# Earlier low-part split of the third expert tile, ahead of the last round of half-score top-16 on the Vector engine

A Trainium2 kernel in raw Bass, reviewed for correctness before it was run.

## The reference

~~~python
import math
import jax, jax.numpy as jnp
from jax import lax
import numpy as np
D_MODEL = 1024
BATCH = 1
SEQ = 512
DEPTH = 2
HEAD_DIM = 64
N_Q_HEADS = 16
N_KV_HEADS = 4
Q_PER_KV = N_Q_HEADS // N_KV_HEADS
WINDOW = 128
BLOCK = 128
ROPE_THETA = 10000.0
ATTN_Q_W = N_Q_HEADS * HEAD_DIM
ATTN_KV_W = N_KV_HEADS * HEAD_DIM
CONV_DIM = D_MODEL
CONV_WIDTH = 31
IN_COLS = ATTN_Q_W + 2 * ATTN_KV_W + 2 * CONV_DIM + 2 * D_MODEL
N_KEYS = 128
N_EXPERTS = N_KEYS * N_KEYS
N_RET_HEADS = 8
D_KEY = 256
HALF_KEY = D_KEY // 2
TOPK_HALF = 16
TOPK = 16
PEER_CHUNK = 128
EPS = 1e-6
NEG_INF = -1e30
kernel_name = "hybrid_swa_conformer_peer_adaln"
def rms_norm(x, g):
    xf = x.astype(jnp.float32)
    y = xf * lax.rsqrt(jnp.mean(xf * xf, axis=-1, keepdims=True) + EPS)
    return (y * g.astype(jnp.float32)).astype(x.dtype)
def layer_norm(x, g, b):
    xf = x.astype(jnp.float32)
    mu = jnp.mean(xf, axis=-1, keepdims=True)
    var = jnp.mean(jnp.square(xf - mu), axis=-1, keepdims=True)
    y = (xf - mu) * lax.rsqrt(var + EPS)
    return (y * g.astype(jnp.float32) + b.astype(jnp.float32)).astype(x.dtype)
def rope_tables(positions):
    inv = ROPE_THETA ** (-jnp.arange(0, HEAD_DIM, 2, dtype=jnp.float32) / HEAD_DIM)
    ang = positions.astype(jnp.float32)[..., None] * inv
    return jnp.cos(ang)[:, :, None, :], jnp.sin(ang)[:, :, None, :]
def apply_rope(t, cos, sin):
    t1, t2 = jnp.split(t.astype(jnp.float32), 2, axis=-1)
    return jnp.concatenate([t1 * cos - t2 * sin, t2 * cos + t1 * sin], axis=-1).astype(t.dtype)
def sliding_window_attention(q, k, v, sinks):
    B, S = q.shape[0], q.shape[1]
    nb = S // BLOCK
    qb = q.reshape(B, nb, BLOCK, N_KV_HEADS, Q_PER_KV, HEAD_DIM)
    def band(t):
        tb = t.reshape(B, nb, BLOCK, N_KV_HEADS, HEAD_DIM)
        prev = jnp.concatenate([jnp.zeros_like(tb[:, :1]), tb[:, :-1]], axis=1)
        return jnp.concatenate([prev, tb], axis=2)
    kb, vb = band(k), band(v)
    s = jnp.einsum('bnqgrd,bnkgd->bngrqk', qb, kb).astype(jnp.float32) * (HEAD_DIM ** -0.5)
    qi = jnp.arange(BLOCK)[:, None]
    kj = jnp.arange(2 * BLOCK)[None, :]
    diff = qi + BLOCK - kj
    in_window = (diff >= 0) & (diff < WINDOW)
    key_abs = jnp.arange(nb)[:, None, None] * BLOCK + kj[None] - BLOCK
    mask = in_window[None] & (key_abs >= 0)
    s = jnp.where(mask[None, :, None, None], s, NEG_INF)
    sink = sinks.astype(jnp.float32).reshape(N_KV_HEADS, Q_PER_KV)[None, None, :, :, None, None]
    m = jnp.maximum(jnp.max(s, axis=-1, keepdims=True), sink)
    p = jnp.exp(s - m)
    p = p / (jnp.sum(p, axis=-1, keepdims=True) + jnp.exp(sink - m))
    o = jnp.einsum('bngrqk,bnkgd->bnqgrd', p.astype(vb.dtype), vb)
    return o.reshape(B, S, N_Q_HEADS * HEAD_DIM)
def causal_depthwise_conv(u, w, b):
    y = lax.conv_general_dilated(u, w[:, None, :].astype(u.dtype), window_strides=(1,),
                                 padding=[(CONV_WIDTH - 1, 0)],
                                 dimension_numbers=('NWC', 'WIO', 'NWC'),
                                 feature_group_count=u.shape[-1])
    return y + b.astype(u.dtype)
def hybrid_mixer(h, cos, sin, w_in, q_norm_g, k_norm_g, sinks, w_o_attn,
                 conv_w, conv_b, conv_ln_g, conv_ln_b, w_o_conv, w_out):
    B, S, _ = h.shape
    z = h @ w_in
    cuts = [ATTN_Q_W, ATTN_Q_W + ATTN_KV_W, ATTN_Q_W + 2 * ATTN_KV_W,
            ATTN_Q_W + 2 * ATTN_KV_W + 2 * CONV_DIM]
    q, k, v, glu, gates = jnp.split(z, cuts, axis=-1)
    q = apply_rope(rms_norm(q.reshape(B, S, N_Q_HEADS, HEAD_DIM), q_norm_g), cos, sin)
    k = apply_rope(rms_norm(k.reshape(B, S, N_KV_HEADS, HEAD_DIM), k_norm_g), cos, sin)
    v = v.reshape(B, S, N_KV_HEADS, HEAD_DIM)
    attn = sliding_window_attention(q, k, v, sinks) @ w_o_attn
    ga, gb = jnp.split(glu, 2, axis=-1)
    u = ga * jax.nn.sigmoid(gb)
    u = causal_depthwise_conv(u, conv_w, conv_b)
    u = jax.nn.silu(layer_norm(u, conv_ln_g, conv_ln_b))
    conv = u @ w_o_conv
    g_attn, g_conv = jnp.split(gates, 2, axis=-1)
    merged = jax.nn.sigmoid(g_attn) * attn + jax.nn.sigmoid(g_conv) * conv
    return merged @ w_out
def peer(h, w_query, sub_keys, u_tab, v_tab):
    B, S, D = h.shape
    T = B * S
    xt = h.reshape(T, D)
    q = (xt @ w_query).reshape(T, N_RET_HEADS, 2, HALF_KEY)
    s = jnp.einsum('thpd,hpnd->thpn', q, sub_keys).astype(jnp.float32)
    s_half, i_half = lax.top_k(s, TOPK_HALF)
    cand_s = (s_half[:, :, 0, :, None] + s_half[:, :, 1, None, :]).reshape(T, N_RET_HEADS, TOPK_HALF * TOPK_HALF)
    cand_i = (i_half[:, :, 0, :, None] * N_KEYS + i_half[:, :, 1, None, :]).reshape(T, N_RET_HEADS, TOPK_HALF * TOPK_HALF)
    top_s, pos = lax.top_k(cand_s, TOPK)
    ids = jnp.take_along_axis(cand_i, pos, axis=-1)
    gates = jax.nn.softmax(top_s, axis=-1)
    def chunk(args):
        xc, idc, gc = args
        a = jax.nn.gelu(jnp.einsum('chkd,cd->chk', u_tab[idc], xc).astype(jnp.float32), approximate=False)
        coef = (gc * a).astype(xc.dtype)
        return jnp.einsum('chk,chkd->cd', coef, v_tab[idc])
    nc = T // PEER_CHUNK
    y = lax.map(chunk, (xt.reshape(nc, PEER_CHUNK, D),
                        ids.reshape(nc, PEER_CHUNK, N_RET_HEADS, TOPK),
                        gates.reshape(nc, PEER_CHUNK, N_RET_HEADS, TOPK)))
    return y.reshape(B, S, D)
def setup_inputs(seed: int = 0) -> dict:
    key = jax.random.key(seed)
    ks = jax.random.split(key, 24)
    f32 = jnp.float32
    D = D_MODEL
    def nrm(k, shape, scale):
        return jax.random.normal(k, shape, f32) * scale
    x = jax.random.normal(ks[0], (BATCH, SEQ, D), f32)
    c = jax.random.normal(ks[1], (BATCH, D), f32)
    offset = jax.random.randint(ks[2], (BATCH, 1), 0, 1024, dtype=jnp.int32)
    positions = (jnp.arange(SEQ, dtype=jnp.int32)[None, :] + offset).astype(jnp.int32)
    return {
        "x": x,
        "c": c,
        "positions": positions,
        "ada_w": nrm(ks[3], (DEPTH, D, 6 * D), 0.5 * D ** -0.5),
        "ada_b": nrm(ks[4], (DEPTH, 6 * D), 0.01),
        "norm_mix_g": 1.0 + nrm(ks[5], (DEPTH, D), 0.05),
        "w_in": nrm(ks[6], (DEPTH, D, IN_COLS), D ** -0.5),
        "q_norm_g": 1.0 + nrm(ks[7], (DEPTH, HEAD_DIM), 0.05),
        "k_norm_g": 1.0 + nrm(ks[8], (DEPTH, HEAD_DIM), 0.05),
        "attn_sinks": nrm(ks[9], (DEPTH, N_Q_HEADS), 0.5),
        "w_o_attn": nrm(ks[10], (DEPTH, ATTN_Q_W, D), ATTN_Q_W ** -0.5),
        "conv_w": nrm(ks[11], (DEPTH, CONV_WIDTH, CONV_DIM), CONV_WIDTH ** -0.5),
        "conv_b": nrm(ks[12], (DEPTH, CONV_DIM), 0.01),
        "conv_ln_g": 1.0 + nrm(ks[13], (DEPTH, CONV_DIM), 0.05),
        "conv_ln_b": nrm(ks[14], (DEPTH, CONV_DIM), 0.01),
        "w_o_conv": nrm(ks[15], (DEPTH, CONV_DIM, D), CONV_DIM ** -0.5),
        "w_out": nrm(ks[16], (DEPTH, D, D), D ** -0.5),
        "norm_ffn_g": 1.0 + nrm(ks[17], (DEPTH, D), 0.05),
        "peer_w_query": nrm(ks[18], (DEPTH, D, N_RET_HEADS * D_KEY), D ** -0.5),
        "peer_sub_keys": nrm(ks[19], (DEPTH, N_RET_HEADS, 2, N_KEYS, HALF_KEY), HALF_KEY ** -0.5),
        "peer_u": nrm(ks[20], (DEPTH, N_EXPERTS, D), D ** -0.5),
        "peer_v": nrm(ks[21], (DEPTH, N_EXPERTS, D), 0.5),
    }
def reference(x, c, positions, ada_w, ada_b, norm_mix_g, w_in, q_norm_g, k_norm_g, attn_sinks,
              w_o_attn, conv_w, conv_b, conv_ln_g, conv_ln_b, w_o_conv, w_out, norm_ffn_g,
              peer_w_query, peer_sub_keys, peer_u, peer_v):
    cos, sin = rope_tables(positions)
    c_act = jax.nn.silu(c)
    for l in range(DEPTH):
        mod = c_act @ ada_w[l] + ada_b[l]
        sh1, sc1, g1, sh2, sc2, g2 = [m[:, None, :] for m in jnp.split(mod, 6, axis=-1)]
        h = rms_norm(x, norm_mix_g[l]) * (1.0 + sc1) + sh1
        x = x + g1 * hybrid_mixer(h, cos, sin, w_in[l], q_norm_g[l], k_norm_g[l], attn_sinks[l],
                                  w_o_attn[l], conv_w[l], conv_b[l], conv_ln_g[l], conv_ln_b[l],
                                  w_o_conv[l], w_out[l])
        h = rms_norm(x, norm_ffn_g[l]) * (1.0 + sc2) + sh2
        x = x + g2 * peer(h, peer_w_query[l], peer_sub_keys[l], peer_u[l], peer_v[l])
    return x
_drawn_inputs = setup_inputs
def setup_inputs(seed=0):
    import zlib
    import numpy as np
    out = dict(_drawn_inputs(seed))
    spreads = {}
    factors = {'ada_b': 3.225,
     'norm_mix_g': 3.809,
     'q_norm_g': 8.0,
     'k_norm_g': 8.0,
     'attn_sinks': 8.0,
     'conv_b': 8.0,
     'conv_ln_g': 3.986,
     'conv_ln_b': 8.0}
    for name, (base, spread) in spreads.items():
        noise = np.random.default_rng([zlib.crc32(name.encode()), seed]).standard_normal(out[name].shape)
        drawn = base * np.exp(spread * noise) if base else spread * noise
        out[name] = __import__('jax').numpy.asarray(drawn.astype(out[name].dtype))
    for name, factor in factors.items():
        out[name] = (out[name] * factor).astype(out[name].dtype)
    return out
~~~

## The kernel before

This version passed the check below.

Parts that the change does not touch are left out, as marked.

~~~python
from contextlib import ExitStack
import numpy as np
import concourse.bass as bass
from concourse import mybir
F32 = mybir.dt.float32
F32R = mybir.dt.float32r
F16 = mybir.dt.float16
U32 = mybir.dt.uint32
I32 = mybir.dt.int32
ALU = mybir.AluOpType
ACT = mybir.ActivationFunctionType
AX = mybir.AxisListType.X
P = 128
DEPTH, D, T = 2, 1024, 512
C = D // P
HEAD, NKV, R = 64, 4, 4
NB = T // P
TAPS = 31
PAD = TAPS - 1
NKEYS = 128
RH, TOPK = 8, 16
EPS = 1e-6
LOWEST = -3.0e38
EARLY = 2
FIRST_GATES = 4
ND = T - P
NBD = NB - 1
GROUP = 8
GROUPS = ND // GROUP
U_ROUTE = 28
U_POOL = 2
LOW_EVERY = 3000
C_FIRST, C_TILES = 33, 85
HALF = 64
HALF_GROUPS = HALF // GROUP
STORED = ND // HALF - 2
NS = STORED * HALF
PARTS = 16
STORE_TILES = 12
PART = NKEYS // PARTS
EXP_TILE = 27
SLOTS = 4
ADA_ALL = 6 * C
ADA_1 = 2 * C
ADA_2 = 6 * C
LN_STEPS = 2 * C
PAIRS = ((0, 3, TOPK), (3, TOPK, 4))
CAND = sum((a1 - a0) * b for a0, a1, b in PAIRS)
ROW4 = PAIRS[1][0] * TOPK // 4 - PAIRS[1][0]
DOTS_FIRST, DOTS_BY_GROUP = 4, 114
GATE_UP = 32768.0
TOP_STEPS = RH * 45 + NB * 64 + 5
I_K, I_V, I_Q = 2 * EARLY, 2 * EARLY + 2, 2 * EARLY + 4
I_GLU = I_Q + C - 2 * EARLY
I_AG = 28
I_AO = I_AG + FIRST_GATES
I_AP = I_AO + FIRST_GATES
I_CG = 44
I_CP = I_CG + 2 * FIRST_GATES
I_OUT = 60
I_QRY = 68
I_U = 84
I_W = I_U + NKEYS
NT = I_W + NKEYS
NE = I_W
O_GN = 0
O_CW = O_GN + 2 * C
O_CB = O_CW + C * TAPS
O_LG = O_CB + C
O_LB = O_LG + C
O_QG = O_LB + C
O_KG = O_QG + 1
O_SK = O_KG + 1
O_AB = O_SK + NKV * R
O_UB = O_AB + 6 * C
O_VB = O_UB + 1
PL = O_VB + 1
UNITS = NB * NKV
EARLY_TAPS = (0, 0, 0, 0, 5, 4, 3, 2, 2, 2, 2, 3, 3, 3, 3, 3)
UNIT_TAPS = (7, 7, 7, 6) + (8,) * (UNITS - 4)
GATE_TAPS = 7
ADDED = {5: (1, 2, 3, 4), 6: (5,)}
MIDDLE_LOADS = {54: (0, 1), 56: (2, 3), 58: (4, 5, 6), 60: (7, 8, 9, 10), 62: (11, 12, 13, 14),
                64: (15, 16, 17, 18), 66: (19, 20, 21, 22), 67: (23,), 69: (24, 25, 26), 71: (27,),
                76: (28,), 78: (29,), 80: (30,), 82: (31,)}
MIDDLE_USES = {53: (0, 1, 2), 55: (3, 4, 5, 6), 57: (7, 8, 9, 10), 59: (11, 12, 13, 14),
               60: (15, 16), 61: (17, 18), 62: (19, 20), 63: (21, 22), 64: (23,),
               70: (24,), 72: (25,), 74: (26,), 76: (27,), 78: (28,), 80: (29,), 82: (30,), 84: (31,)}
def gate_tile(c):
    return 2 * c if c < EARLY else I_GLU + 2 * c
def unit(u):
    p, n, pair = u // (2 * NB), u // 2 % NB, u % 2
    return n, p, pair
def own(n):
    return P if n == 0 else 0
def dots_by(g):
    sides, between = min(g, HALF_GROUPS) + max(0, g - (STORED + 1) * HALF_GROUPS), min(max(0, g - HALF_GROUPS), STORED * HALF_GROUPS)
    whole = 28 * HALF_GROUPS * 2 + 22 * STORED * HALF_GROUPS
    return DOTS_FIRST + (28 * sides + 22 * between) * DOTS_BY_GROUP // whole
def group_tile(g):
    return C_FIRST + g * C_TILES // GROUPS
def product_tile(g):
    return group_tile(g) + 1
K_ID, K_MEAN, K_BLK, K_PERM, K_IOTA, K_MASK, K_INV, K_EPS, K_EPSK, K_EPSQ = 0, 128, 256, 384, 512, 640, 896, 897, 898, 899
NCON = 900
MAGIC = 12582912.0
PI = float(np.float32(3.1415925))
TP1 = 6.28125
TP2 = float(np.float32(0.00193500518798828125))
TP3 = float(2 * np.pi - TP1 - TP2)
def constants():
    k = np.arange(P)
    con = np.zeros((P, NCON), np.float32)
    con[:, K_ID:K_ID + P] = np.eye(P)
    con[:, K_MEAN:K_MEAN + P] = 1.0 / D
    con[:, K_BLK:K_BLK + P] = (k[:, None] // HEAD == k[None] // HEAD)
    half = HEAD // 2
    con[:, K_IOTA:K_IOTA + P] = k[None]
    diff = k[:, None] + P - np.arange(2 * P)[None]
    seen = (diff >= 0) & (diff < P)
    con[:, K_MASK:K_MASK + 2 * P] = np.where(seen, 0.0, -1e30)
    inv = np.float32(10000.0) ** (-np.arange(0, HEAD, 2, dtype=np.float32) / np.float32(HEAD))
    con[:, K_INV] = np.where(k % HEAD < half, -1.0, 1.0) * inv[k % half]
    con[:, K_EPS] = EPS / D ** 2
    con[:, K_EPSK] = EPS
    con[:, K_EPSQ] = EPS * HEAD
    return con
def build_trunk(nc, stream, u_rows, ada, params_d, keys_d, con_d, x_d, c_d, pos_d, c_scr, g_scr, out_d):
    with ExitStack() as ctx:
        region_base = [nc.sbuf_base]
        def at(name, off_kb, shape, dt=F32):
            return nc.alloc_sbuf_tensor_at(name, shape, dt, offset=off_kb)
        def sem(name):
            return ctx.enter_context(nc.semaphore(name))
        cur = [-(-region_base[0] // 64) * 64]
        def keep(name, shape, dt=F32):
            n = 4
            for d in shape[1:]:
                n *= d
            n = n * mybir.dt.size(dt) // 4
            t = at(name, cur[0], shape, dt)
            cur[0] += -(-n // 64) * 64
            return t
        xT = keep("xT", [P, C, T])
        h_hi_base = cur[0]
        h_hi = keep("h_hi", [P, C, T], F32R)
        h_lo_base = cur[0]
        h_lo = keep("h_lo", [P, C, T], F32R)
        raw_base = cur[0]
        raw = keep("raw", [P, 4, C, P])
        w_lo = at("w_lo", raw_base, [P, 4, C, P], F32R)
        w_hi = keep("w_hi", [P, 4, C, P], F32R)
        con = keep("con", [P, NCON])
        params = keep("params", [P, DEPTH, PL])
        lp = keep("lp", [P, PL])
        cact = keep("cact", [P, D])
        mv = keep("mv", [P, 3 * C])
        md = keep("md", [P, 6 * C])
        gs = keep("gs", [P, 2, C])
        macc = keep("macc", [P, 4])
        spare = keep("spare", [P, 32])
        st = keep("st", [P, 2, 6, R])
        rs = keep("rs", [P, 2 * NB])
        rq = keep("rq", [P, 2, 2 * NB * R])
        cosT = keep("cosT", [P, T])
        sinT = keep("sinT", [P, T])
        cur[0] += 960
        rstd_base = cur[0]
        rstd = keep("rstd", [P, T])
        sq_base = cur[0]
        sq = keep("sq", [P, 2, T])
        hx = keep("hx", [P, 2, T])
        hs = keep("hs", [P, 2, T])
        sg = keep("sg", [P, 2, T])
        ident_r = keep("ident_r", [P, P], F32R)
        numbers = keep("numbers", [P, P, 2], F16)
        cur[0] = -(-cur[0] // 64) * 64
        base = cur[0]
        KB = 1024
        assert base + 91 * KB <= nc.sbuf_usable_end, (base, nc.sbuf_usable_end)
        o_hi = at("o_hi", base, [P, C, T], F32R)
        o_lo = at("o_lo", base + 16 * KB, [P, C, T], F32R)
        qT = at("qT", base + 32 * KB, [P, C, T])
        kT = at("kT", base + 48 * KB, [P, 2, P + T])
        vn = at("vn", base + 53 * KB, [P, NB + 1, NKV * HEAD])
        uT = at("uT", base + 58 * KB, [P, C, PAD + T])
        n_hi = at("n_hi", base + 58 * KB, [P, C, T], F32R)
# ... lines 188 to 204 left out
        qk = at("qk", base + 16 * KB, [P, 4, T])
        v16 = at("v16", base + 24 * KB, [P, NB, 2 * RH, TOPK])
        i16 = at("i16", base + 28 * KB, [P, NB, 2 * RH, TOPK], U32)
        eq = at("eq", base + 32 * KB, [P, 2, RH, TOPK, TOPK], F16)
        cand = at("cand", base + 40 * KB, [P, RH, CAND])
        small = base + 48 * KB
        i16h = at("i16h", small, [P, 2, RH, TOPK], F16)
        places = at("places", small + 512, [P, TOPK], F16)
        ab_two = at("ab_two", base + 44 * KB, [P, 2, RH * TOPK, 2], F16)
        t16 = at("t16", base + 45 * KB, [P, NB, RH, TOPK])
        p16 = at("p16", small + 1536, [P, RH, TOPK], U32)
        shifted = at("shifted", small + 2048, [P, 3, RH * TOPK], U32)
        parts = at("parts", small + 3584, [P, 3, RH * TOPK])
        abf = at("abf", small + 5120, [P, 2, RH * TOPK])
        line4 = at("line4", small + 6144, [P, RH * TOPK])
        esum = at("esum", base + 47 * KB, [P, 2, NB, RH])
        row_no = at("row_no", small + 6784, [P, 2, P])
        routed = at("routed", small + 8192, [P, NB, 3, RH * TOPK])
        ij = at("ij", base + 64 * KB, [P, 2, ND], F16)
        gate_hi = at("gate_hi", base + 64 * KB + 1536, [P, ND], F16)
# ... lines 225 to 231 left out
        stage = at("stage", base, [P, 2, NKEYS, HALF])
        keys = at("keys", base + 74 * KB, [P, 2 * RH, NKEYS])
        one_i = at("one_i", base + 74 * KB, [P, 2, GROUP // 2, P, 2], F16)
        one_j = at("one_j", base + 78 * KB, [P, 2, GROUP // 2, P, 2], F16)
# ... lines 236 to 248 left out
        ps = ctx.enter_context(nc.psum_tensor("ps", [P, 8, 512], F32))
# ... lines 250 to 365 left out
        def _(sp):
# ... lines 367 to 379 left out
            with sp.Fori(0, DEPTH) as l:
# ... lines 381 to 411 left out
                with sp.Fori(20 // 4, 52 // 4) as r:
                    for s in range(4):
                        load(s, l * NT + 4 * r + s)
                for i in range(52, I_U):
                    load(i % 4, l * NT + i)
                    for k in MIDDLE_LOADS.get(i, ()):
                        load_middle(k)
                with sp.Fori(I_U // 4, (I_U + U_ROUTE) // 4 + 1) as r:
                    for s in range(4):
                        load(s, l * NT + 4 * r + s)
# ... lines 422 to 427 left out
                for u in range(U_ROUTE + 4, NKEYS + 4):
                    load(u % 4, l * NT + I_U + u)
                    for hb in range(STORED):
                        at = u - 4 - product_tile((hb + 1) * HALF_GROUPS - 1) - 1
# ... lines 432 to 488 left out
        def _(pe):
# ... lines 490 to 499 left out
            with pe.Fori(0, DEPTH) as l:
# ... lines 501 to 674 left out
                half_scores(0)
                for i in range(I_QRY + 2, I_U):
                    proj(i, h_hi, h_lo)
                    half_scores(i - 1 - I_QRY)
                half_scores(I_U - 1 - I_QRY)
                pe.wait_ge(id_r, 1)
                for c in range(C):
# ... lines 682 to 685 left out
                def u_tiles(u0, n):
                    with pe.Fori(0, n // 4) as r:
                        for s in range(4):
                            product(s, l * NT + I_U + u0 + 4 * r + s,
                                    l * (NE // 2) + (I_U + u0) // 2 + 2 * r + s // 2 + 1, h_hi, h_lo, t0=P)
                def u_tile(u):
                    product(u % 4, l * NT + I_U + u, l * (NE // 2) + (I_U + u) // 2 + 1, h_hi, h_lo, t0=P)
                def c_group(g):
                    pe.wait_ge(lr_done, l * GROUPS + g + 1)
# ... lines 695 to 717 left out
                W_ORDER = tuple(range(2, C)) + (0, 1)
# ... lines 719 to 754 left out
        def _(act):
# ... lines 756 to 774 left out
            with act.Fori(0, DEPTH) as l:
# ... lines 776 to 962 left out
                def half_scores_in(hp):
# ... lines 964 to 966 left out
                    nc.scalar.copy(S_ring[:, hp % 8], ps[:, 2 + hp % 4].rearrange("t (b n) -> t b n", b=NB)).then_inc(r_ev, 1)
                for i in range(I_QRY, I_U):
                    high_at(i + 2)
                    act.wait_ge(tile_done, l * NT + i + 5)
                    nc.scalar.copy(qk[:, i % 4], ps[:, i % 2]).then_inc(bank_read[i % 2], 1)
                    if i > I_QRY:
                        half_scores_in(i - 1 - I_QRY)
                half_scores_in(I_U - 1 - I_QRY)
                act.wait_ge(h_tr, l + 1)
                for k in range(2):
                    nc.scalar.copy(h_tok[:, 4 * k:4 * k + 4, 0:P],
                                   ps[:, 6 + k].rearrange("t (c d) -> t c d", c=4)).then_inc(h_ev, 1)
                def u_tile(u):
                    high_at(I_U + u + 2)
                    b = u % 2
                    act.wait_ge(g_st[b], (l * (NKEYS // 2) + u // 2) * 16 + 16)
                    act.wait_ge(tile_done, l * NT + I_U + u + 5)
                    nc.scalar.activation(g_out[:, b], ps[:, b, 0:ND], ACT.Gelu).then_inc(bank_read[b], 1)
                    act.wait_ge(bank_read[b], read_no(I_U + u))
                    act.dma_start(g_scr[u], g_out[:, b]).then_inc(g_st[b], 16)
                def coef_high(s, r):
# ... lines 988 to 1038 left out
        def _(dve):
# ... lines 1040 to 1108 left out
            with dve.Fori(0, DEPTH) as l:
                def w_low(i):
                    dve.wait_ge(hi_done, l * NT + i + 1)
                    nc.vector.tensor_tensor(w_lo[:, i % 4], raw[:, i % 4], w_hi[:, i % 4].bitcast(F32),
# ... lines 1113 to 1226 left out
                for i in range(I_Q + C):
                    w_low(i + 2)
                    if i < I_K and i % 2 == 1:
                        gated(i // 2)
# ... lines 1231 to 1245 left out
                for u in range(UNITS):
# ... lines 1247 to 1254 left out
                    if u + 2 < UNITS:
                        masked(u + 2)
                    w_low(I_Q + C + u + 2)
                    taps(UNIT_TAPS[u] - UNIT_TAPS[u] // 2)
                    if u == 2 * (C - EARLY):
# ... lines 1260 to 1264 left out
                for i in range(I_AO, I_CG):
                    taps(GATE_TAPS)
                    w_low(i + 2)
                    if i < I_AP:
                        m = i - I_AO
                        dve.wait_ge(bank_read[m % 2], read_no(I_AG + m))
                        attn_gated(m, i, agate[:, m])
                    elif i % 2 == 1:
                        m = FIRST_GATES + (i - I_AP) // 2
                        dve.wait_ge(bank_read[0], read_no(i - 1))
                        attn_gated(m, i, sg[:, m % 2])
                w_low(I_CG + 2)
                taps(C * TAPS)
                dve.wait_ge(ln_mm, l * (C + 5) + C)
                for c in range(C):
                    nc.vector.tensor_tensor(yT[:, c], yT[:, c], ps[:, 7], ALU.subtract).then_inc(ln_step, 1)
                    if c == 2:
                        w_low(I_CG + 3)
                w_low(I_CG + 4)
                dve.wait_ge(ln_sq, l * C + 6)
                nc.vector.tensor_tensor(x_squares[:, 4], x_squares[:, 4], x_squares[:, 5], ALU.add).then_inc(ln_sum, 1)
                dve.wait_ge(ln_sq, l * C + C)
                nc.vector.tensor_tensor(x_squares[:, 6], x_squares[:, 6], x_squares[:, 7], ALU.add).then_inc(ln_sum, 1)
                dve.wait_ge(ln_sum, 3 * l + 2)
                nc.vector.tensor_tensor(x_squares[:, 4], x_squares[:, 4], x_squares[:, 6], ALU.add).then_inc(ln_sum, 1)
                w_low(I_CG + 5)
                dve.wait_ge(ln_root, l + 1)
                nc.vector.reciprocal(rstd[:], rstd[:]).then_inc(ln_inv, 1)
                dve.wait_ge(ln_inv, l + 1)
                def conv_low(c):
                    dve.wait_ge(ln_hi, l * C + c + 1)
                    nc.vector.tensor_tensor(n_lo[:, c], hs[:, c % 2], n_hi[:, c].bitcast(F32),
                                            ALU.subtract).then_inc(ln_lo, 1)
                for c in range(C):
                    if c >= 2:
                        dve.wait_ge(ln_silu, l * C + c - 1)
                    nc.vector.tensor_tensor(hx[:, c % 2], yT[:, c], rstd[:], ALU.mult).then_inc(ln_step, 1)
                    if c >= 1:
                        conv_low(c - 1)
                conv_low(C - 1)
                for m in range(C):
                    if m < FIRST_GATES:
                        i = I_CG + FIRST_GATES + m
                        w_low(i + 2)
                        dve.wait_ge(tile_done, l * NT + i + 5)
                        dve.wait_ge(bank_read[m % 2], read_no(I_CG + m))
                        if m >= 2:
                            dve.wait_ge(late_gate, 2 * l + m - 1)
                        b, gate = m % 2, cgate[:, m]
                    else:
                        i = I_CG + 2 * m + 1
                        w_low(i + 1)
                        w_low(i + 2)
                        dve.wait_ge(bank_read[0], read_no(i - 1))
                        dve.wait_ge(tile_done, l * NT + i + 5)
                        b, gate = 1, sg[:, m % 2]
                    if m < 2:
                        dve.wait_ge(ln_silu, (l + 1) * C)
                    nc.vector.tensor_tensor(hx[:, m % 2], ps[:, b], gate, ALU.mult).then_inc(bank_read[b], 1)
                    dve.wait_ge(bank_read[b], read_no(i))
                    nc.vector.tensor_tensor(hx[:, m % 2], hx[:, m % 2], qT[:, m], ALU.add).then_inc(mrg, 1)
                    middle_rows(i) if m < C - 1 else None
                    dve.wait_ge(mrg_hi, l * C + m + 1)
                    nc.vector.tensor_tensor(o_lo[:, m], hx[:, m % 2], o_hi[:, m].bitcast(F32),
                                            ALU.subtract).then_inc(mrg_lo, 1)
                middle_rows(I_OUT - 1)
                dve.wait_ge(mod_step, l * ADA_ALL + ADA_1 + C + 1)
                nc.vector.tensor_tensor(md[:, 2 * C:3 * C], md[:, 2 * C:3 * C], lp[:, O_AB + 2 * C:O_AB + 3 * C],
                                        ALU.add).then_inc(mod_sum, 1)
                dve.wait_ge(mod_sum, 4 * l + 2)
                def add_square(c):
                    dve.wait_ge(sq_done, l * C + c + 1)
                    if c >= 2:
                        dve.wait_ge(sq_added, l * (C - 2) + c - 1)
                    nc.vector.tensor_tensor(x_squares[:, 0], x_squares[:, 0], x_squares[:, c], ALU.add).then_inc(sq_added, 1)
                for c in range(C):
                    i = I_OUT + c
                    if c == C - 1:
                        add_square(C - 2)
                    if i + 2 < I_QRY:
                        w_low(i + 2)
                    dve.wait_ge(tile_done, l * NT + i + 5)
                    nc.vector.scalar_tensor_tensor(out=xT[:, c], in0=ps[:, c % 2], scalar=md[:, 2 * C + c:2 * C + c + 1],
                                                   in1=xT[:, c], op0=ALU.mult, op1=ALU.add).then_inc(bank_read[c % 2], 1)
                    middle_rows(i)
                    for k in ADDED.get(c, ()):
                        add_square(k)
                    if i == I_OUT + 4:
                        dve.wait_ge(mod_step, l * ADA_ALL + 5 * C + 1)
                        nc.vector.tensor_tensor(md[:, 3 * C:5 * C], md[:, 3 * C:5 * C], lp[:, O_AB + 3 * C:O_AB + 5 * C],
                                                ALU.add).then_inc(mod_sum, 1)
                        dve.wait_ge(mod_sum, 4 * l + 3)
                        nc.vector.scalar_tensor_tensor(out=gs[:, 1], in0=md[:, 4 * C:5 * C], scalar=1.0, in1=lp[:, C:2 * C],
                                                       op0=ALU.add, op1=ALU.mult).then_inc(lay, 1)
                w_low(I_QRY)
                w_low(I_QRY + 1)
                norm(1)
                count = [0]
                dots = [0]
                lows = [U_POOL]
                spent = [LOW_EVERY]
                def u_low():
                    u = lows[0]
                    lows[0] += 1
                    dve.wait_ge(hi_done, l * NT + I_U + u + 1)
                    nc.vector.tensor_tensor(w_lo[:, u % 4], raw[:, u % 4], w_hi[:, u % 4].bitcast(F32),
                                            ALU.subtract).then_inc(lo_done, 1)
                def mark(ins, ns=0):
                    count[0] += 1
                    ins.then_inc(top_step, 1)
                    spent[0] += ns
                    if ns and spent[0] >= LOW_EVERY:
                        spent[0] -= LOW_EVERY
                        u_low()
                def settle():
                    dve.wait_ge(top_step, l * TOP_STEPS + count[0])
                def guard():
                    mark(nc.vector.memset(spare[:, 0:1], 0.0))
                def dot():
                    n, k = dots[0], dots[0] % SLOTS
                    dots[0] += 1
                    dve.wait_ge(row_in[k], (l * (2 * P // SLOTS) + n // SLOTS + 1) * 16)
                    row = gbuf[:, k].rearrange("t (c d) -> t c d", c=C)
                    nc.vector.tensor_tensor_reduce(out=row, in0=row, in1=h_tok[:, :, 0:P], scale=1.0, scalar=0.0,
                                                   op0=ALU.mult, op1=ALU.add,
                                                   accum_out=a_sp[:, n:n + 1]).then_inc(row_used, 1)
                def top16(segments, ns=0):
                    def found(r8):
                        for vals, ids, src in segments:
                            mark(nc.vector.max(vals[:, 8 * r8:8 * r8 + 8], src), ns)
                        settle()
                        guard()
                        for vals, ids, src in segments:
                            mark(nc.vector.max_index(ids[:, 8 * r8:8 * r8 + 8], vals[:, 8 * r8:8 * r8 + 8], src), ns)
                    found(0)
                    settle()
                    guard()
                    for vals, ids, src in segments:
                        mark(nc.vector.match_replace(src, vals[:, 0:8], src, LOWEST), ns)
                    settle()
                    guard()
                    found(1)
                in_pairs = numbers[:].rearrange("k (o n) b -> k o n b", o=1)
                for b in range(RH):
                    w_low(I_QRY + 2 * b + 2)
                    w_low(I_QRY + 2 * b + 3)
                    dve.wait_ge(r_ev, l * 16 + 2 * b + 2)
                    guard()
                    top16([(v16[:, tt, hp], i16[:, tt, hp], S_ring[:, hp % 8, tt])
                           for hp in (2 * b, 2 * b + 1) for tt in range(NB)])
                    settle()
                    nc.vector.memset(spare[:, 21 + b:22 + b], 0.0).then_inc(s_read, 1)
                    middle_rows(I_QRY + 2 * b + 2)
                dve.wait_ge(mod_step, l * ADA_ALL + ADA_ALL + 1)
                nc.vector.tensor_tensor(md[:, 5 * C:6 * C], md[:, 5 * C:6 * C], lp[:, O_AB + 5 * C:O_AB + 6 * C],
                                        ALU.add).then_inc(mod_sum, 1)
                dve.wait_ge(lo_done, l * NT + I_U + U_POOL + 4)
                nc.vector.memset(spare[:, 0:1], 0.0)
                for tt in range(NB):
                    v4 = v16[:, tt].rearrange("t (h p) k -> t h p k", p=2)
                    c0 = 0
                    for a0, a1, nb in PAIRS:
                        n = (a1 - a0) * nb
                        mark(nc.vector.tensor_tensor(
                            cand[:, :, c0:c0 + n].rearrange("t h (a b) -> t h a b", b=nb),
                            v4[:, :, 0, a0:a1].rearrange("t h (k o) -> t h k o", o=1).broadcast_to([P, RH, a1 - a0, nb]),
                            v4[:, :, 1, 0:nb].rearrange("t h (o k) -> t h o k", o=1).broadcast_to([P, RH, a1 - a0, nb]),
                            ALU.add), 500)
                        c0 += n
                    mark(nc.vector.tensor_copy(i16h[:].rearrange("t p h k -> t h p k"),
                                               i16[:, tt].rearrange("t (h p) k -> t h p k", p=2)), 350)
                    mark(nc.vector.tensor_copy(places[:], iota[:, 0:TOPK]), 100)
                    settle()
                    guard()
                    top16([(t16[:, tt, h], p16[:, h], cand[:, h]) for h in range(RH)], 210)
                    settle()
                    pos = p16[:].rearrange("t h k -> t (h k)")
                    mark(nc.vector.tensor_scalar(shifted[:, 0], pos, 4, None, ALU.logical_shift_right), 200)
                    mark(nc.vector.tensor_scalar(shifted[:, 1], pos, 2, None, ALU.logical_shift_right), 200)
                    mark(nc.vector.tensor_copy(parts[:, 2], pos), 250)
                    settle()
                    if tt == NB - 1:
                        mark(nc.vector.tensor_copy(esum[:, 0].rearrange("t b (h o) -> t (b h) o", o=1),
                                                   t16[:].rearrange("t b h k -> t (b h) k")[:, :, 0:1]))
                        settle()
                        nc.vector.tensor_tensor(t16[:].rearrange("t b h k -> t (b h) k"), t16[:].rearrange("t b h k -> t (b h) k"),
                                                esum[:, 0].rearrange("t b (h o) -> t (b h) o", o=1)
                                                .broadcast_to([P, NB * RH, TOPK]), ALU.subtract).then_inc(g_exp, 1)
                    mark(nc.vector.tensor_copy(parts[:, 0:2], shifted[:, 0:2]), 350)
                    settle()
                    mark(nc.vector.scalar_tensor_tensor(out=abf[:, 0], in0=parts[:, 1], scalar=float(ROW4), in1=parts[:, 0],
                                                        op0=ALU.subtract, op1=ALU.max), 300)
                    settle()
                    mark(nc.vector.tensor_scalar(line4[:], abf[:, 0], 4.0, float(4 * ROW4), ALU.mult, ALU.add), 300)
                    settle()
                    mark(nc.vector.scalar_tensor_tensor(out=line4[:], in0=abf[:, 0], scalar=float(TOPK), in1=line4[:],
                                                        op0=ALU.mult, op1=ALU.min), 300)
                    settle()
                    mark(nc.vector.tensor_tensor(abf[:, 1], parts[:, 2], line4[:], ALU.subtract), 300)
                    settle()
                    mark(nc.vector.tensor_copy(ab_two[:], abf[:].rearrange("t p (k o) -> t p k o", o=1)
                                               .broadcast_to([P, 2, RH * TOPK, 2])), 600)
                    settle()
                    n = 2 * RH * TOPK
                    mark(nc.vector.tensor_tensor(
                        eq[:].rearrange("t p h k (a b) -> t (p h k) a b", b=2),
                        ab_two[:].rearrange("t p k (o b) -> t (p k) o b", o=1).broadcast_to([P, n, TOPK // 2, 2]),
                        places[:].rearrange("t (o a b) -> t o a b", o=1, b=2).broadcast_to([P, n, TOPK // 2, 2]),
                        ALU.is_equal), 2250)
                    settle()
                    e3 = eq[:].rearrange("t p h k a -> t (p h) k a")
                    mark(nc.vector.tensor_tensor(
                        e3, e3, i16h[:].rearrange("t p h (o a) -> t (p h) o a", o=1).broadcast_to([P, 2 * RH, TOPK, TOPK]),
                        ALU.mult), 2250)
                    settle()
                    e2 = eq[:].rearrange("t p h k a -> t (p h k) a")
                    for half in (8, 4, 2):
                        mark(nc.vector.tensor_tensor(e2[:, :, 0:half], e2[:, :, 0:half], e2[:, :, half:2 * half], ALU.add), 150 * half)
                        settle()
                    mark(nc.vector.tensor_tensor(routed[:, tt, 0:2].rearrange("t p (k o) -> t (p k) o", o=1),
                                                 e2[:, :, 0:1], e2[:, :, 1:2], ALU.add), 400)
                    settle()
                    if tt == 0:
                        mark(nc.vector.scalar_tensor_tensor(out=row_no[:, 0], in0=routed[:, 0, 0], scalar=float(NKEYS),
                                                            in1=routed[:, 0, 1], op0=ALU.mult, op1=ALU.add))
                        mark(nc.vector.scalar_tensor_tensor(out=row_no[:, 1], in0=routed[:, 0, 1], scalar=float(P),
                                                            in1=routed[:, 0, 0], op0=ALU.mult, op1=ALU.add))
                        settle()
                        nc.vector.tensor_scalar(ids_v[:], row_no[:, 1], lp[:, O_VB:O_VB + 1], None, ALU.add)
                        nc.vector.tensor_scalar(ids_u[:], row_no[:, 0], lp[:, O_UB:O_UB + 1], None,
                                                ALU.add).then_inc(ids_in, 1)
                dve.wait_ge(g_exp, 2 * l + 2)
                mark(nc.vector.tensor_reduce(esum[:, 1].rearrange("t b h -> t (b h)"), t16[:].rearrange("t b h k -> t (b h) k"),
                                             AX, ALU.add))
                settle()
                mark(nc.vector.reciprocal(esum[:, 0], esum[:, 1]))
                settle()
                for t0, t1, gates in ((1, NB, routed[:, 1:NB, 2]), (0, 1, g_sp[:].rearrange("t (o n) -> t o n", o=1))):
                    ins = nc.vector.tensor_tensor(gates.rearrange("t b (h k) -> t b h k", h=RH), t16[:, t0:t1],
                                                  esum[:, 0, t0:t1].rearrange("t b (h o) -> t b h o", o=1)
                                                  .broadcast_to([P, t1 - t0, RH, TOPK]), ALU.mult)
                    if t0:
                        ins.then_inc(rt_ready, 1)
                assert count[0] == TOP_STEPS, count[0]
                while lows[0] < U_ROUTE + 3:
                    u_low()
                dve.wait_ge(h_ev, 2 * l + 2)
                for n in range(DOTS_FIRST):
                    dot()
                    if n == 1:
                        u_low()
                for tt in range(1, NB):
                    dve.wait_ge(rt_tr, l * NBD + tt)
                    cols, gate = slice(P * (tt - 1), P * tt), ps[:, 2 + tt, 2 * P:3 * P]
                    nc.vector.tensor_scalar(gate_hi[:, cols], gate, GATE_UP, None, ALU.mult).then_inc(gate_high, 1)
                    nc.vector.tensor_copy(ij[:, :, cols], ps[:, 2 + tt, 0:2 * P].rearrange("k (c t) -> k c t", c=2))
                    dve.wait_ge(gate_high, l * NBD + tt)
                    nc.vector.scalar_tensor_tensor(out=gate_lo[:, cols], in0=gate, scalar=GATE_UP, in1=gate_hi[:, cols],
                                                   op0=ALU.mult, op1=ALU.subtract).then_inc(rt_ev, 1)
                dve.wait_ge(rt_ev, (l + 1) * NBD)
                cube = [P, GROUP // 2, NKEYS, 2]
                def spread_out(x, g):
                    return x[:, GROUP * g:GROUP * (g + 1)].rearrange("k (a o b) -> k a o b", o=1, b=2).broadcast_to(cube)
                for g in range(GROUPS):
                    while lows[0] <= min(group_tile(g) + 1, NKEYS - 1):
                        u_low()
                    dve.wait_ge(c_mm, l * 2 * GROUPS + 2 * g + 2)
                    nc.vector.tensor_tensor(one_j[:, g % 2], in_pairs.broadcast_to(cube), spread_out(ij[:, 1], g),
                                            ALU.is_equal).then_inc(j_done, 1)
                    nc.vector.tensor_tensor(one_i[:, g % 2], in_pairs.broadcast_to(cube), spread_out(ij[:, 0], g), ALU.is_equal)
                    dve.wait_ge(j_done, l * GROUPS + g + 1)
                    nc.vector.tensor_tensor(gated_hi[:, g % 2], one_j[:, g % 2], spread_out(gate_hi, g), ALU.mult)
                    nc.vector.tensor_tensor(gated_lo[:, g % 2], one_j[:, g % 2], spread_out(gate_lo, g),
                                            ALU.mult).then_inc(lr_done, 1)
                    while dots[0] < dots_by(g + 1):
                        dot()
                while lows[0] < NKEYS:
                    u_low()
                    dot()
                while dots[0] < P:
                    dot()
                def weigh(k, r):
                    at_k = dve.snap(4 * r + k)
# ... lines 1548 to 1608 left out
                prepare(l + 1)
                w_low(NT)
                w_low(NT + 1)
                for c in range(C):
                    dve.wait_ge(y_tr, l * C + c + 1)
# ... lines 1614 to 1616 left out
_OUT = [((1, T, D), "float32")]
def lay_tiles(w):
    return w.reshape(C, P, -1, P).transpose(2, 1, 0, 3)
def kernel(**inputs):
# ... lines 1621 to 1643 left out
    params = np.concatenate([
# ... lines 1645 to 1647 left out
        np.tile(a["q_norm_g"], (1, 2)).T[:, :, None], np.tile(a["k_norm_g"], (1, 2)).T[:, :, None],
# ... lines 1649 to 1651 left out
    arrays = {
# ... lines 1653 to 1655 left out
        "params_in": params,
        "sub_keys": a["peer_sub_keys"].reshape(DEPTH, 2 * RH, NKEYS, P).transpose(0, 3, 1, 2),
        "constants": constants(),
        "x_in": a["x"][0].T.reshape(C, P, T).transpose(1, 0, 2),
# ... lines 1660 to 1664 left out
    aps = [nc.dram_tensor(k, v.shape, mybir.dt.from_np(v.dtype), kind="ExternalInput").ap() for k, v in arrays.items()]
    c_scr = nc.dram_tensor("c_scratch", (STORED, P, NKEYS, HALF), F32).ap()
    g_scr = nc.dram_tensor("gelu_scratch", (NKEYS, P, ND), F32).ap()
    out = nc.dram_tensor("trunk_out", (P, C, T), F32, kind="ExternalOutput").ap()
# ... lines 1669 to 1673 left out
~~~

## The change

The Vector engine computes the low part of each weight tile, and the Tensor engine cannot multiply a tile until its low part exists. The change computes the low part of expert tile 2 before the last retrieval-head top-16 rather than after it, so the Tensor engine has three expert tiles to work on during that long stretch. `U_POOL` becomes 3, so that the later paced calls begin at the next tile. One extra `guard()` carries the score wait, and `TOP_STEPS` grows by one to count it.

~~~diff
--- before.py
+++ after.py
@@ -27,9 +27,9 @@
 NBD = NB - 1
 GROUP = 8
 GROUPS = ND // GROUP
 U_ROUTE = 28
-U_POOL = 2
+U_POOL = 3
 LOW_EVERY = 3000
 C_FIRST, C_TILES = 33, 85
 HALF = 64
 HALF_GROUPS = HALF // GROUP
@@ -48,9 +48,9 @@
 CAND = sum((a1 - a0) * b for a0, a1, b in PAIRS)
 ROW4 = PAIRS[1][0] * TOPK // 4 - PAIRS[1][0]
 DOTS_FIRST, DOTS_BY_GROUP = 4, 114
 GATE_UP = 32768.0
-TOP_STEPS = RH * 45 + NB * 64 + 5
+TOP_STEPS = RH * 45 + NB * 64 + 6
 I_K, I_V, I_Q = 2 * EARLY, 2 * EARLY + 2, 2 * EARLY + 4
 I_GLU = I_Q + C - 2 * EARLY
 I_AG = 28
 I_AO = I_AG + FIRST_GATES
@@ -1408,8 +1408,11 @@
                 for b in range(RH):
                     w_low(I_QRY + 2 * b + 2)
                     w_low(I_QRY + 2 * b + 3)
                     dve.wait_ge(r_ev, l * 16 + 2 * b + 2)
+                    if b == RH - 1:
+                        guard()
+                        w_low(I_U + 2)
                     guard()
                     top16([(v16[:, tt, hp], i16[:, tt, hp], S_ring[:, hp % 8, tt])
                            for hp in (2 * b, 2 * b + 1) for tt in range(NB)])
                     settle()
~~~

## The check

The check is the build for the chip, then a run in the instruction-level simulator with its race detector on. The run must end, and the outputs must be finite and agree with the reference within bounds. The ways it can end:

A. it passes
B. a data race: two accesses to the same memory (SBUF, PSUM or DRAM) that nothing orders, a PSUM bank conflict among them
C. a semaphore race: a wait that different increments can meet, or an increment or clear that is not ordered with a wait and can change what the wait sees
D. deadlock or hang: instructions wait on each other for ever, whether the build finds the cycle, the simulator stops, or the run times out
E. NaN or inf turns up in an output or on the way
F. wrong values: finite, but they differ from the reference by more than the check allows
G. a read of memory that was never written or still holds another tile's data, or an access out of bounds
H. the build refuses the kernel: no space, an operand or instruction that the hardware rules do not allow, or a check of the builder such as low-precision accumulation
I. the chip stops the program with an error

## The review, before the run

**Step count.** `top16` with eight segments marks 17 + 1 + 8 + 1 + 17 = 44 steps. With its guard, each `b` marks 45. Each `tt` marks 64. The single marks are one at `tt == NB - 1`, two at `tt == 0`, and the reduce and reciprocal, five in all. The new guard makes `RH * 45 + NB * 64 + 6`, so the assert holds. `settle()` uses `l * TOP_STEPS + count[0]`, so the second layer stays aligned.

**Each tile split once.** The `b` loop's paired calls reach `I_QRY + 17`, which is `I_U + 1`. The new call does `I_U + 2`, and `lows = [U_POOL]` starts at 3. No tile is skipped or repeated, and `lo_done` still rises in tile order. The wait `l * NT + I_U + U_POOL + 4` rises by one, matched by the one increment added before it.

**Deadlock at the new call.** `w_low(I_U + 2)` needs ScalarE's `high_at(I_U + 2)`, the first line of `u_tile(0)`.
- Before it, ScalarE runs `half_scores_in(15)`, already proved by the `r_ev` wait for 16.
- It then waits `h_tr` and makes two copies. The shown inputs to that transpose are ready before this top-16.
- The tile uses slot 86 % 4 = 2, last held by tile 82. Score 15 needs tile 83's projection, so tile 82 is finished and the load can go.
- SP's `load_middle(31)` sits ahead of tile 85's load, which the same `b` already required.

No shown edge needs round 7 to finish first. A wait in the omitted transpose lines, or before ScalarE's first `u_tile`, is the remaining risk.

**Deadlock at the paced calls.** Every `u_low` position now asks for one tile later.
- One `tt` adds 1450 + 8400 + 650 + 9150 = 19650 ns. At the `g_exp` increment in the last `tt`, 69450 ns have accumulated. With `spent` starting at 3000, that gives 24 calls, tiles 3 to 26.
- If ScalarE stops for the exponential before tile `EXP_TILE` = 27, it has already made highs through tile 28. Two tiles of margin remain.
- The whole loop makes 27 calls, tiles 3 to 29, and those above 26 come after `g_exp` is raised.
- `while lows[0] < U_ROUTE + 3` then does tile 30 alone. From there the sequence equals the old one.
- Loads through tile 31 lie in the SP loop that ends at tile 115.

**Weight slot.** `w_lo` lies over `raw`. The `hi_done` wait follows the load and ScalarE's read of `raw`. The load follows the Tensor engine's last use of the slot. This protection is the same as for the old `u_low(2)`.

**Scores.** The `r_ev` wait still precedes the first guard and all of `top16`. The `s_read` increment keeps its place after `settle()`, so ring reuse is unchanged.

**Least trusted place.** Two guards write `spare[:, 0:1]`, with only the `w_low` and its `hi_done` wait between them. No wait covers the first guard's `top_step`; elsewhere a `settle()` separates guards. This is write after write on one FIFO engine, and nothing reads the column. Existing code already relies on in-order completion: `one_i` and `gated_hi` carry no increment, and the Tensor engine sees them through `lr_done` on the later `gated_lo`. The hazard the Trainium skill measures in "VectorE: DVE Perf Modes" is a read after a write. A detector that demands a semaphore for every same-engine overlap could still object.

**Other.** There are no new PSUM accesses, shapes, dtypes or partition offsets. The arithmetic is identical, only moved earlier.

Chances: A 77%, B 10%, C 2%, D 7%, E 0.5%, F 1.5%, G 0.5%, H 1%, I 0.5%.

Forecast: A

## The result

The version failed with a data race.

~~~text
RaceCondition: Single-core race (core 0)
WRITE(spare_63) without proper synchronization with prior op WRITE(spare_63) which is DVE instruction #1191, but this WRITE is only synchronized with DVE instructions through #1185.
Prior Instruction I-20673 : DVE Memset wait:S[r_ev]>=R[DVE_tmp_19148] out=[dt.float32@spare_63_set:[[32, 128], [1, 1]]] mode=Const constant=0  update:S[top_step]++1
Current Instruction I-20678 : DVE Memset out=[dt.float32@spare_63_set:[[32, 128], [1, 1]]] mode=Const constant=0  update:S[top_step]++1
~~~

## The repair

A later version passed the same check. Against the failing version:

~~~diff
--- before.py
+++ after.py
@@ -43,19 +43,19 @@
 ADA_ALL = 6 * C
 ADA_1 = 2 * C
 ADA_2 = 6 * C
 LN_STEPS = 2 * C
 PAIRS = ((0, 3, TOPK), (3, TOPK, 4))
 CAND = sum((a1 - a0) * b for a0, a1, b in PAIRS)
 ROW4 = PAIRS[1][0] * TOPK // 4 - PAIRS[1][0]
 DOTS_FIRST, DOTS_BY_GROUP = 4, 114
 GATE_UP = 32768.0
-TOP_STEPS = RH * 45 + NB * 64 + 6
+TOP_STEPS = RH * 45 + NB * 64 + 5
 I_K, I_V, I_Q = 2 * EARLY, 2 * EARLY + 2, 2 * EARLY + 4
 I_GLU = I_Q + C - 2 * EARLY
 I_AG = 28
 I_AO = I_AG + FIRST_GATES
 I_AP = I_AO + FIRST_GATES
 I_CG = 44
 I_CP = I_CG + 2 * FIRST_GATES
 I_OUT = 60
 I_QRY = 68
@@ -1404,19 +1404,18 @@
                     settle()
                     guard()
                     found(1)
                 in_pairs = numbers[:].rearrange("k (o n) b -> k o n b", o=1)
                 for b in range(RH):
                     w_low(I_QRY + 2 * b + 2)
                     w_low(I_QRY + 2 * b + 3)
                     dve.wait_ge(r_ev, l * 16 + 2 * b + 2)
                     if b == RH - 1:
-                        guard()
                         w_low(I_U + 2)
                     guard()
                     top16([(v16[:, tt, hp], i16[:, tt, hp], S_ring[:, hp % 8, tt])
                            for hp in (2 * b, 2 * b + 1) for tt in range(NB)])
                     settle()
                     nc.vector.memset(spare[:, 21 + b:22 + b], 0.0).then_inc(s_read, 1)
                     middle_rows(I_QRY + 2 * b + 2)
                 dve.wait_ge(mod_step, l * ADA_ALL + ADA_ALL + 1)
                 nc.vector.tensor_tensor(md[:, 5 * C:6 * C], md[:, 5 * C:6 * C], lp[:, O_AB + 5 * C:O_AB + 6 * C],
~~~

## Which parts matter

Each of these was run through the same check:

- only the part of the repair at lines 52 to 52 (from `TOP_STEPS = RH * 45 + NB * 64 + 6`) of the failing version: was refused by the build ("AssertionError: 622 /   line 1672, in kernel: build_trunk(nc, *aps, c_scr, g_scr, out) /   line 1038, in build_trunk: @block.vector")
- only the part of the repair at lines 1413 to 1413 (from `guard()`) of the failing version: was refused by the build ("AssertionError: 621 /   line 1671, in kernel: build_trunk(nc, *aps, c_scr, g_scr, out) /   line 1038, in build_trunk: @block.vector")

## Why

**The fault.** In trip `b == RH - 1` of the `b` loop the change produces this order on the Vector engine:

1. `dve.wait_ge(r_ev, l * 16 + 2 * b + 2)`
2. the added `guard()`, which is `mark(nc.vector.memset(spare[:, 0:1], 0.0))`
3. `w_low(I_U + 2)`, which is a wait on `hi_done` and a subtraction into `w_lo`
4. the old `guard()`, a second memset of `spare[:, 0:1]`

Both memsets write the same column. `mark` gives each a `top_step` increment, but an increment orders nothing until something waits for it. The only wait shown between the two is the one on `hi_done`. It concerns the high part of tile `I_U + 2`, which does not depend on the first memset.

The tool's message matches this pair. The prior instruction is a memset that carries `wait:S[r_ev]` and `update:S[top_step]++1`, so it is a guard placed directly behind the score wait. The current instruction is a memset of the same column with the same update and no wait printed. The earlier write is Vector instruction #1191, and the later one is ordered only after instructions through #1185.

Everywhere else shown in this routine, two guards have a `settle()` between them. `settle()` waits until `top_step` reaches `l * TOP_STEPS + count[0]`, and that count includes the earlier guard. Inside `top16` each `guard()` directly follows a `settle()`. Across trips, the `settle()` after `top16` separates the last guard of one trip from the first guard of the next. The added guard is the only one shown with no `settle()` before the next.

**The repair.** Deleting the first `guard()` removes the earlier of the two writes. The column then has one write in that place, as in the other trips. This is a cure: the unordered pair is gone. The remaining guard and `top16` still come after the `r_ev` wait.

Changing `TOP_STEPS` from `+ 6` to `+ 5` is bookkeeping for the deleted step. 8 · 45 + 4 · 64 + 5 is 621, and with `+ 6` it is 622. The runs of the parts agree. With only the constant repaired, the code still marks 622 steps and the build stops at `AssertionError: 622`. With only the guard removed, it marks 621 against an expected 622 and stops at `AssertionError: 621`. Neither run reached the simulator, so the two lines have to change together, but only the guard line concerns the race.

The early `w_low(I_U + 2)` and `U_POOL = 3` are untouched by the repair and pass the check. They are not the fault.

A `settle()` between the two guards, with `+ 6` kept, should also order the writes (not run). A different column of `spare` for the added guard should remove the overlap instead, if nothing else uses that column (not run).

**Not settled.** Which instruction is #1185 is not shown. It may be the last step covered by the `settle()` of the preceding trip, but `middle_rows` is left out, so the six-instruction gap cannot be counted. The message also does not say in which layer the pair was reported.

## On a chip

Harm on a chip is unlikely: both memsets write 0.0 to the same column, so either order leaves the same bytes, and no line shown reads `spare[:, 0:1]`. The Trainium skill calls the Vector queue strictly first-in first-out, and the stale results it measures without a semaphore are reads after writes; a write after a write is not measured. This rests on the code and those pages, and lines left out could still read the column.

## The review in hindsight

The review found the exact pair, wrote that "No wait covers the first guard's `top_step`; elsewhere a `settle()` separates guards", and even said that a strict detector could object. It then gave B 10% and forecast A.

The step that went wrong is this one: "Existing code already relies on in-order completion: `one_i` and `gated_hi` carry no increment, and the Tensor engine sees them through `lr_done` on the later `gated_lo`." In that precedent there is a wait. The consumer waits for a later instruction of the same engine, and the wait covers the earlier ones. Between the two guards nothing waits for the first guard or for any later Vector instruction. The review gave most of its weight, with no precedent for it, to first-in first-out order alone satisfying the detector.

The code hinted otherwise before any run. In many of the lines shown the engine waits on its own semaphores: `dve.wait_ge(j_done, l * GROUPS + g + 1)` stands before `one_j` is read by the same engine, and `settle()` stands before each guard inside `top16`. The memsets that signal `s_read` use a separate column per trip, `spare[:, 21 + b:22 + b]`.

The counting of steps, tile order and slot reuse was sound. The repaired version keeps the early split and passes.

## What to carry to other kernels

When a helper that writes a fixed scratch location gains another call, find the wait that covers the previous call's write, even if both run on one engine and write the same value. Here the race detector did not accept program order on one engine in place of a wait: an increment on the first write does not help until a wait ahead of the second write covers it, and a wait on a semaphore that does not depend on the first write is no substitute. A precedent in which a later wait covers earlier instructions does not justify a pair with no such wait at all.
